# A change to a kernel

A Trainium2 kernel in raw Bass. Each change is traced through the code before it is run; then its result is given, and at the end why.

## The inputs

From the reference program:

~~~python
D_MODEL = 1024
BATCH = 1
SEQ = 1024
DEPTH = 2
CHUNK = 64
Q_BLOCK = 128
N_MIXERS = 2
N_DIFF_LAYERS = (DEPTH + N_MIXERS - 1) // N_MIXERS
N_MLA_LAYERS = DEPTH // N_MIXERS
DA_HEAD_DIM = 64
DA_HEADS = D_MODEL // (2 * DA_HEAD_DIM)
MLA_HEADS = 16
MLA_NOPE = 64
MLA_ROPE = 32
MLA_V = 64
MLA_Q_LORA = 512
MLA_KV_LORA = 256
ROPE_THETA = 10000.0
REL_BUCKETS = 32
REL_MAX_DIST = 128
D_FF = 4 * D_MODEL
DEEPNORM_ALPHA = (2 * DEPTH) ** 0.25
DEEPNORM_BETA = (8 * DEPTH) ** -0.25
LN_EPS = 1e-5
RMS_EPS = 1e-6
kernel_name = 'hybrid_diffattn_mla_deepnorm_adaln_encoder'
F32 = jnp.float32
~~~

The reference program's inputs, by name, type and shape:

~~~text
x: float32 [1, 1024, 1024]
c: float32 [1, 1024]
pos_offset: int32 [1]
ada_w: float32 [2, 1024, 6144]
ada_b: float32 [2, 6144]
ln_g: float32 [2, 2, 1024]
ln_b: float32 [2, 2, 1024]
rel_table: float32 [32, 8]
da_w_qkv: float32 [1, 1024, 3072]
da_w_o: float32 [1, 1024, 1024]
da_lam_q1: float32 [1, 64]
da_lam_k1: float32 [1, 64]
da_lam_q2: float32 [1, 64]
da_lam_k2: float32 [1, 64]
da_subln_w: float32 [1, 128]
mla_w_down: float32 [1, 1024, 800]
mla_q_norm_w: float32 [1, 512]
mla_w_uq: float32 [1, 512, 1536]
mla_kv_norm_w: float32 [1, 256]
mla_w_ukv: float32 [1, 256, 2048]
mla_w_o: float32 [1, 1024, 1024]
ffn_w1: float32 [2, 1024, 4096]
ffn_w2: float32 [2, 4096, 1024]
~~~

## The kernel

This version passes the check below. Parts that the changes do not touch are left out, as marked.

~~~python
import math
from contextlib import ExitStack
import concourse.bass as bass
from concourse import mybir
F32 = mybir.dt.float32
F32R = mybir.dt.float32r
I32 = mybir.dt.int32
ALU = mybir.AluOpType
ACT = mybir.ActivationFunctionType
P = 128
D = 1024
S = 1024
KT = D // P
HALF = 512
NH = S // HALF
NQ = S // P
DEPTH = 2
D_FF = 4 * D
CHUNK = 64
# ... lines 20 to 22 left out
NOPE, ROPE, VD = 64, 32, 64
# ... lines 24 to 30 left out
SCALE1 = (NOPE + ROPE) ** -0.5
MASKED = -1e30
# ... lines 33 to 55 left out
def rel_ranges():
    nb, exact = REL_BUCKETS // 2, REL_BUCKETS // 4
    def bucket(rel):
        n = abs(rel)
        if n >= exact:
            k = 0
            while k < exact - 1 and n ** exact >= exact ** exact * (REL_MAX_DIST // exact) ** (k + 1):
                k += 1
            n = exact + k
        return n + (nb if rel > 0 else 0)
    runs, start = [], -(S - 1)
    for r in range(-(S - 1), P + 1):
        if r == P or bucket(r) != bucket(start):
            runs.append((start, r, bucket(start)))
            start = r
    return runs
def encoder(nc, x, c, pos_offset, ada_w, ada_b, ln_g, ln_b, rel_table, w_qkv, w_o0, lq1, lk1, lq2,
            lk2, subln_w, w_down, q_norm_w, w_uq, kv_norm_w, w_ukv, w_o1, ffn_w1, ffn_w2, consts, out,
            o_d, z_d, bias_d, bias_t):
    ctx = ExitStack()
    with ctx:
        def sb(name, shape, dt=F32):
            return ctx.enter_context(nc.sbuf_tensor(name, shape, dt))
        def ps(name, cols):
            return ctx.enter_context(nc.psum_tensor(name, [P, cols], F32))
        def sem(name):
            return ctx.enter_context(nc.semaphore(name))
        U = sb("U", [P, 2, KT, S], F32R)
        X = sb("X", [P, KT, S])
        H = sb("H", [P, 16 * S], F32R)
        raw = sb("raw", [P, 2, KT * P])
        W = sb("W", [P, 2, 2, KT * P], F32R)
        ada = sb("ada", [P, 2, 2, BW])
        acc = sb("acc", [P, BW])
        tmp = sb("tmp", [P, 4, HALF])
        ostage = sb("ostage", [P, 2, PAIR], F32R)
        cst = sb("cst", [P, P + 2])
        ones = sb("ones", [P, P])
        mod = sb("mod", [P, DEPTH * 48])
        adab = sb("adab", [P, DEPTH * 48])
# ... lines 96 to 102 stand in the diff
        H_mlp = H[:, :].rearrange("p (a t s) -> p a t s", a=2, t=KT)
        def qs(p, comp): return H[:, (5 * p + comp) * S:(5 * p + comp + 1) * S]
        def ks(p, comp): return H[:, (5 * p + 2 + comp) * S:(5 * p + 3 + comp) * S]
        def kl(p): return H[:, (5 * p + 4) * S:(5 * p + 5) * S]
        V0 = H[:, 10 * S:12 * S].rearrange("p (a b e) -> p a b e", a=2, b=NQ)
        AT = H[:, 12 * S:16 * S].rearrange("p (a b q) -> p a b q", a=2, b=NQ)
        def q1(p, a): return H[:, (4 * p + a) * S:(4 * p + a + 1) * S]
        def k1(p, a): return H[:, (4 * p + 2 + a) * S:(4 * p + 3 + a) * S]
        V1 = H[:, 8 * S:9 * S].rearrange("p (b e) -> p b e", b=NQ)
        prob = [X[:, 0, :], X[:, 1, :]]
        diff = [X[:, 2, :], X[:, 3, :]]
        bias = [X[:, 4, :], X[:, 5, :]]
        vT = X[:, 6, :]
        osq, oraw, orstd, ofin = (X[:, 7, i * PAIR:(i + 1) * PAIR] for i in range(4))
        bvec = X[0:HEADS0, 6:8, :].rearrange("p a s -> p (a s)")[:, 0:bias_d.shape[1]]
        mask1, vT1, cosT, sinT = X[:, 2, :], X[:, 5, :], X[:, 6, :], X[:, 7, :]
        obot, osum = X[:, 4, 0:PAIR], X[:, 4, PAIR:2 * PAIR]
        ropeA, ropeB = tmp[:, 0, :], tmp[:, 1, :]
        KR = slice(NOPE, NOPE + ROPE)
        PA = [ps("PA0", HALF), ps("PA1", HALF)]
        SC = [ps("SC0", S), ps("SC1", S)]
        TB = ps("TB", HALF)
        VB = ps("VB", HALF)
        dense_bank = [PA[0][:, :], PA[1][:, :], SC[0][:, 0:HALF], SC[0][:, HALF:S]]
        mean = acc[:, :]
        eps_ln, eps_rms = st[:, 11:12], st[:, 12:13]
        MUB, VARB = SC[1][:, 0:HALF], SC[1][:, HALF:S]
        consts_in = sem("consts_in"); vecs_in = sem("vecs_in"); x_in = [sem("x_in0"), sem("x_in1")]; rel_in = sem("rel_in")
        w_in = [sem("w_in0"), sem("w_in1")]; w_hi = sem("w_hi"); w_lo = sem("w_lo");
        swap_in = [sem("swap_in0"), sem("swap_in1")]
        ada_in = [sem("ada_in0"), sem("ada_in1")]; ada_macs = sem("ada_macs")
        modp = sem("modp"); mod_done = sem("mod_done")
        d_ready = sem("d_ready"); d_evac = sem("d_evac"); relu_done = sem("relu_done"); h_hi = sem("h_hi")
        h_ready = sem("h_ready")
        ones_set = sem("ones_set"); vec_t = sem("vec_t"); vec_done = sem("vec_done")
        dve_seq = sem("dve_seq"); act_seq = sem("act_seq"); pool_seq = sem("pool_seq")
        lam_e = sem("lam_e"); lam_d = sem("lam_d"); lam_p = sem("lam_p"); lam_set = sem("lam_set")
        sig_e = sem("sig_e"); cact_set = sem("cact_set"); aff_set = sem("aff_set")
        bvec_set = sem("bvec_set"); bvec_out = sem("bvec_out"); bias_spread = sem("bias_spread")
        bias_in = [sem("bias_in0"), sem("bias_in1")]; bias_masked = sem("bias_masked")
# ... lines 143 to 148 left out
        pos_set = sem("pos_set"); rope_arg = sem("rope_arg"); rope_set = sem("rope_set")
        ln_l = sem("ln_l"); ln_m = sem("ln_m"); ln_f = sem("ln_f"); mask_set = sem("mask_set"); pos_in = sem("pos_in"); rn_l = sem("rn_l")
# ... lines 151 to 184 left out
        def _(sp):
            def load_slab(g0, hi, src, kt):
                slot = g0 % 2
                if g0 >= 2:
                    sp.wait_ge(w_lo, g0 + 2 * hi - 1)
                sp.dma_start(raw[:, slot, 0:kt * P].rearrange("p (t n) -> p t n", n=P), src)\
                    .then_inc(w_in[slot], 16)
            def qkv_slab(g0, hi, h, j):
                load_slab(g0, hi, w_src(w_qkv, j * KT + h, KT), KT)
            sp.dma_start(cst[:, :], consts).then_inc(consts_in, 16)
# ... lines 195 to 210 left out
            sp.dma_start(posi[:, :], pos_offset.rearrange("(o n) -> o n", o=1).to_broadcast([P, 1])).then_inc(pos_in, 16)
# ... lines 212 to 224 left out
            def store_o(l, h, pair, rows):
                s = HS[l]
                sp.wait_ge(s["o_lo"], 4 * h + pair + 1)
                sp.dma_start(o_d[bass.ds(rows * h, rows), :, pair * PAIR:(pair + 1) * PAIR],
                             ostage[0:rows, :, :].bitcast(F32)).then_inc(s["o_stored"], 16)
# ... lines 230 to 261 left out
            def wo_phase(l, w, g, slabs_loaded):
                rows = P if l == 0 else VD
# ... lines 264 to 300 left out
            def uq_slab(g0, hi, h):
                slot = g0 % 2
                sp.wait_ge(w_lo, g0 + 2 * hi - 1)
# ... lines 304 to 306 left out
                load_swapped(slot, QT, lambda src: head[:, :, bass.ds(h * 96 + NOPE + src, ROPE // 2)])
            def ukv_slab(g0, hi, h):
                load_slab(g0, hi, w_src(w_ukv, h, KVT), KVT)
# ... lines 310 to 313 left out
            def heads1(h0, i, last=False):
                h = h0 + 2 * i
                g0 = G_HEADS1 + 2 * h0
                final = last and h0 % 2
                if last and h0 % 2 == 0:
                    load_slab(g0 + 4, 2 * i, w_src(w_o1, 0, KT), KT)
                    load_slab(g0 + 5, 2 * i, w_src(w_o1, 1, KT), KT)
                elif not final:
                    uq_slab(g0 + 4, 2 * i, h + 2)
                    ukv_slab(g0 + 5, 2 * i, h + 2)
                if final:
                    sp.wait_ge(HS[1]["pj_ready"], 4 * HEADS1)
                    sp.wait_ge(HS[1]["o_stored"], 16 * 4 * (HEADS1 - 2))
                    load_o(1, 0, KT - 1)
                for pair in range(4):
                    store_o(1, h, pair, VD)
            with sp.Fori(0, HEADS1 // 2 - 1) as i:
                heads1(0, i)
                heads1(1, i)
            heads1(0, HEADS1 // 2 - 1, True)
            heads1(1, HEADS1 // 2 - 1, True)
            wo_phase(1, w_o1, G_WO1, 2)
            mlp_loads(1, G_MLP1)
            for n in range(KT * NH):
                hf, t = n // KT, n % KT
                sp.wait_ge(fin_e, n + 1)
                sp.dma_start(out[0, hf * HALF:(hf + 1) * HALF, t * P:(t + 1) * P]
                             .rearrange("(q p) d -> p q d", p=P),
                             tmp[:, 2 + n % 2, :].rearrange("p (q d) -> p q d", d=P)).then_inc(fin_out[n % 2], 16)
            for k in range(2):
                sp.wait_ge(fin_out[k], 16 * KT)
        @block.gpsimd
        def _(pool):
            own = Seq(pool, pool_seq)
            def ada_loads(l, b, nb):
                src = ada_w[l].rearrange("(t p) n -> p t n", p=P)
                for u in range(KT // 2):
                    if not (isinstance(nb, int) and 4 * nb + u < 2):
                        pool.wait_ge(ada_macs, 8 * nb + 2 * u - 2)
                    pool.dma_start(ada[:, u % 2, :, :],
                                   src[:, 2 * u:2 * u + 2, bass.ds(b * BW, BW)]).then_inc(ada_in[u % 2], 16)
# ... lines 355 to 362 stand in the diff
                                            lam[0:HEADS0, 4 + b:5 + b].to_broadcast([HEADS0, r1 - r0]))
            ins.then_inc(bvec_set, 1)
            ada_loads(0, 0, 0)
            with pool.Fori(1, 4) as b:
                ada_loads(0, b, b)
            pool.wait_ge(bvec_out, 16)
# ... lines 369 to 374 stand in the diff
                h = h0 + 2 * i
                if not (last and h0 % 2):
                    if not (isinstance(h, int) and h == 0):
                        pool.wait_ge(HS[0]["s_max"], 16 * h)
                    bias_load((h0 + 1) % 2, h + 1, (h0 + 1) // 2 + i)
                ada_loads(0, 4 + h, 4 + h)
            with pool.Fori(0, HEADS0 // 2 - 1) as i:
                heads0(0, i)
                heads0(1, i)
            heads0(0, HEADS0 // 2 - 1, True)
            heads0(1, HEADS0 // 2 - 1, True)
            with pool.Fori(0, BLOCKS) as b:
                ada_loads(1, b, BLOCKS + b)
            pool.wait_ge(zs_out, 16)
            pool.wait_ge(ln_u, KT * NH * 2)
            rows = lambda ap: ap[KR, :]
            both = lambda k: tmp[KR, k:k + 2, :].rearrange("p a s -> p (a s)")
            ang, t2, kk, shifted = rows(cosT), rows(sinT), both(2), both(0)
            own(nc.gpsimd.iota(ang, [[1, S]], base=0, channel_multiplier=0,
                               allow_small_or_imprecise_dtypes=True))
            pool.wait_ge(pos_set, 1)
            own(nc.gpsimd.tensor_scalar(ang, ang, st[KR, 15:16], cst[KR, P:P + 1], ALU.add, ALU.mult))
            two_pi = 2 * math.pi
            c1 = 201 / 32
            c2 = math.floor((two_pi - c1) * 2 ** 21) / 2 ** 21
            c3 = two_pi - c1 - c2
            magic = 1.5 * 2 ** 23
            for scale in (2048.0, 1.0):
                own(nc.gpsimd.tensor_scalar(kk, ang, 1 / (two_pi * scale), magic, ALU.mult, ALU.add))
                own(nc.gpsimd.tensor_scalar(kk, kk, -magic, scale, ALU.add, ALU.mult))
                for part in (c1, c2, c3):
                    own(nc.gpsimd.tensor_scalar(t2, kk, part, 1.0, ALU.mult, ALU.mult))
                    own(nc.gpsimd.tensor_tensor(ang, ang, t2, ALU.subtract))
            own(nc.gpsimd.tensor_scalar(shifted, ang, math.pi / 2, 1.0, ALU.add, ALU.mult))
            own(nc.gpsimd.tensor_scalar(kk, shifted, math.pi, -two_pi, ALU.is_gt, ALU.mult))
            own(nc.gpsimd.tensor_tensor(kk, shifted, kk, ALU.add))
            own(nc.gpsimd.tensor_scalar(kk, kk, PI_DOWN, -PI_DOWN, ALU.min, ALU.max))
            nc.gpsimd.tensor_scalar(ang, ang, PI_DOWN, -PI_DOWN, ALU.min, ALU.max).then_inc(rope_arg, 1)
            def rotate(n, hi, lo, m, done):
                cols = slice(n * HALF, (n + 1) * HALF)
# ... lines 415 to 423 stand in the diff
            for n in range(NH):
                rotate(n, k1(0, 0), k1(0, 1), (d_evac, 2 * (E_DOWN + QT + KVT) + n + 1), rope_done_k)
            pool.wait_ge(rope_done_k, NH)
            for a in range(2):
                nc.gpsimd.tensor_copy(k1(1, a)[KR, :], k1(0, a)[KR, :].bitcast(F32)).then_inc(k_dup, 1)
                pool.wait_ge(k_dup, a + 1)
            pool.wait_ge(cq_ready, 2 * (QT + KVT))
            nc.gpsimd.memset(mask1, 0.0).then_inc(mask_set, 1)
            pool.wait_ge(mask_set, 1)
            nc.gpsimd.memset(mask1[0:CHUNK, S - CHUNK:S], MASKED).then_inc(mask_set, 1)
            pool.wait_ge(mask_set, 2)
            def rope_q(p, h):
                for n in range(NH):
                    rotate(n, q1(p, 0), q1(p, 1), (HS[1]["r_in"], 2 * h + n + 1), HS[1]["rope_done"])
            per = 2 * 4
            own.enter()
            own.body(0, per)
            rope_q(0, 0)
            own.end_body()
            with pool.Fori(0, HEADS1 // 2 - 1) as i:
                for k in range(2):
                    own.body(2 * i + k + 1, per)
                    rope_q((k + 1) % 2, 2 * i + k + 1)
                    own.end_body()
            own.body(HEADS1 - 1, per)
            rope_q(1, HEADS1 - 1)
            own.end_body()
        @block.scalar
        def _(act):
            def split_hi(g0, hi, kt, products, count):
                slot = g0 % 2
                act.wait_ge(w_in[slot], 16 * (g0 // 2 + hi + 1))
                if products is not None:
                    act.wait_ge(products, count)
                nc.scalar.activation(W[:, slot, 0, 0:kt * P], raw[:, slot, 0:kt * P], ACT.Copy).then_inc(w_hi, 1)
            act.wait_ge(vec_done, 1)
            nc.scalar.activation(cact[:, :], vec[:, 0:KT], ACT.Exp, scale=-1.0).then_inc(sig_e, 1)
            act.wait_ge(lam_d, 1)
            nc.scalar.activation(lam[0:1, 0:2], lam[0:1, 0:2], ACT.Exp).then_inc(lam_e, 1)
            split_hi(0, 0, KT, None, 0)
            for n in range(KT * NH):
                t, hf = n // NH, n % NH
                cols = slice(hf * HALF, (hf + 1) * HALF)
                bank = (PA + [TB, VB])[n % 4]
# ... lines 468 to 474 left out
            def copy_qk(p, h, k, n0):
# ... lines 476 to 478 left out
                for comp in range(2):
                    src = PA[n0][comp * HD:(comp + 1) * HD, :]
                    for dst in ((comp,) if k == 0 else (comp, 1 - comp)):
                        out_ap = (qs if k == 0 else ks)(p, comp)[dst * HD:(dst + 1) * HD, cols]
# ... lines 483 to 494 left out
            def t_psum(nb):
                return TB[:, 0:nb * P].rearrange("p (b q) -> p b q", q=P)
            def exps(s, h, qi, comps, sc, dst):
                n = (qi + 1) * P
                act.wait_ge(s["nm_ready"], NQ * h + qi + 1)
                for comp in range(comps):
                    nc.scalar.activation(dst[comp][:, 0:n], dst[comp][:, 0:n], ACT.Exp, bias=st[:, 4 + comp:5 + comp],
                                         scale=sc, accum_out=st[:, 6 + comp:7 + comp]).then_inc(s["p_ready"], 1)
            def rms_of_pair(h, pair):
                act.wait_ge(a0["ms_ready"], 4 * h + pair + 1)
                nc.scalar.activation(orstd, VB[:, PAIR:2 * PAIR], ACT.Ln, scale=1.0 / (2 * HD), bias=eps_rms)\
# ... lines 506 to 508 left out
            def out_hi(s, h, pair, rows, src):
# ... lines 510 to 512 left out
                nc.scalar.activation(ostage[0:rows, 0, :], src, ACT.Copy).then_inc(s["o_hi"], 1)
            def heads0(h0, i, last=False):
# ... lines 515 to 517 left out
                for s in range(NQ + 1):
# ... lines 519 to 524 left out
                    if s < NQ:
# ... lines 526 to 535 left out
                    if s < NQ:
                        act.wait_ge(a0["a_raw"], NQ * h + s + 1)
                        n = (s + 1) * P
                        nc.scalar.activation(diff[s % 2][:, 0:n], diff[s % 2][:, 0:n], ACT.Copy, scale=st[:, 8:9])\
# ... lines 540 to 556 left out
                if proj:
                    copy_v(a0, 6, 4, h + 1, 1, PA[1][:, :], vT[:, HALF:S])
# ... lines 559 to 567 left out
            copy_v(a0, 6, 4, 0, 1, PA[1][:, :], vT[:, HALF:S])
# ... lines 569 to 579 left out
            def layer_norm(m, split):
                for hf in range(NH):
# ... lines 582 to 590 left out
                    nc.scalar.activation(tmp[:, 3, :], VARB, ACT.Ln, scale=1.0 / D, bias=eps_ln).then_inc(ln_l, 1)
                    act.wait_ge(ln_l, n + 1)
                    nc.scalar.activation(tmp[:, 3, :], tmp[:, 3, :], ACT.Exp, scale=-0.5).then_inc(ln_r, 1)
                    def hi_half(t):
                        act.wait_ge(ln_n, 4 * n + t // 2 + 1)
                        nc.scalar.activation(U[:, 0, t, cols], X[:, t, cols], ACT.Identity,
                                             scale=aff[:, A_G, t:t + 1], bias=aff[:, A_B, t:t + 1]).then_inc(ln_h, 1)
                    def residual(t):
                        act.wait_ge(ln_u, KT * n + t + 1)
                        nc.scalar.activation(X[:, t, cols], X[:, t, cols], ACT.Identity,
                                             scale=aff[:, A_AG, t:t + 1], bias=aff[:, A_AB, t:t + 1]).then_inc(ln_z, 1)
# ... lines 602 to 607 left out
                    else:
                        for t in range(KT):
# ... lines 610 to 612 left out
                            nc.scalar.activation(tmp[:, t % 2, :], X[:, t, cols], ACT.Identity,
                                                 scale=aff[:, A_G, t:t + 1], bias=aff[:, A_B, t:t + 1]).then_inc(fin_y, 1)
# ... lines 615 to 652 left out
            def split_uq(g0, hi, h, products, count):
                act.wait_ge(swap_in[1], 32 * h + 32)
                split_hi(g0, hi, QT, products, count)
# ... lines 656 to 667 left out
            kk = tmp[KR, 2:4, :].rearrange("p a s -> p (a s)")
            nc.scalar.activation(sinT[KR, :], cosT[KR, :], ACT.Sin, scale=cst[KR, P + 1:P + 2]).then_inc(rope_set, 1)
            act.wait_ge(rope_set, 1)
            nc.scalar.activation(cosT[KR, :], kk, ACT.Sin).then_inc(rope_set, 1)
            for hf in range(NH):
# ... lines 673 to 676 left out
                nc.scalar.activation(ropeA[KR, :], bank[KR, :], ACT.Copy)
                nc.scalar.activation(ropeB[KR, :], bank[96:96 + ROPE, :], ACT.Copy).then_inc(d_evac, 1)
            n = 0
            for hf in range(NH):
                cols = slice(hf * HALF, (hf + 1) * HALF)
                for k, (t0, t1) in enumerate(((0, QT), (QT, QT + KVT))):
                    for t in range(t0, t1):
                        if n == 0:
                            act.wait_ge(rope_set, 2)
# ... lines 686 to 692 left out
                    nc.scalar.activation(MUB, VARB, ACT.Ln, scale=1.0 / ((t1 - t0) * P), bias=eps_rms)\
# ... lines 694 to 700 left out
            def copy_piece(p, h, piece):
# ... lines 702 to 704 left out
                if piece < 2:
# ... lines 706 to 711 left out
                    nc.scalar.activation(ropeA[KR, :], PA[n0][KR, :], ACT.Copy)
                    nc.scalar.activation(ropeB[KR, :], PA[n0][96:96 + ROPE, :], ACT.Copy).then_inc(a1["r_in"], 1)
                    dst = q1(p, 0)
                else:
                    nc.scalar.activation(vT1[NOPE:P, cols], PA[n0][NOPE:P, :], ACT.Copy).then_inc(a1["v_evac"], 1)
                    dst = k1(p, 0)
                nc.scalar.activation(dst[0:NOPE, cols], PA[n0][0:NOPE, :], ACT.Copy).then_inc(a1["pj_hi"], 1)
            def heads1(h0, i, last=False):
# ... lines 720 to 722 left out
                for s in range(NQ + 1):
                    if s == 0:
                        copy_t(a1, 13 * h, V1[:, :, 0:VD], TB[:, :].rearrange("p (b e) -> p b e", e=VD))
# ... lines 726 to 728 left out
                    if s < NQ:
# ... lines 730 to 735 left out
                    if s < NQ:
                        act.wait_ge(a1["a_raw"], NQ * h + s + 1)
                        n = (s + 1) * P
                        nc.scalar.activation(prob[s % 2][:, 0:n], prob[s % 2][:, 0:n], ACT.Copy, scale=st[:, 8:9])\
                            .then_inc(a1["a_ready"], 1)
                    if s >= 3 and s % 2 == 1:
                        out_hi(a1, h, (s - 3) // 2, VD, osum[0:VD, :])
# ... lines 743 to 750 left out
                out_hi(a1, h, 3, VD, osum[0:VD, :])
            def out_bottom(h, pair):
                act.wait_ge(a1["o_ready"], 4 * h + pair + 1)
                nc.scalar.activation(obot[0:VD, :], VB[VD:P, 0:PAIR], ACT.Copy).then_inc(a1["o_sq"], 1)
            copy_piece(0, 0, 0)
            copy_piece(0, 0, 1)
            split_hi(G_HEADS1 + 1, 0, KVT, d_ready, 2 * (E_DOWN + DOWN_SLABS))
            copy_piece(0, 0, 2)
            copy_piece(0, 0, 3)
            with act.Fori(0, HEADS1 // 2 - 1) as i:
                heads1(0, i)
                heads1(1, i)
            heads1(0, HEADS1 // 2 - 1, True)
            heads1(1, HEADS1 // 2 - 1, True)
            wo_phase(G_WO1, E_WO1, a1["pj_ready"], 4 * HEADS1)
            layer_norm(2, True)
            mlp(1, G_MLP1, E_MLP1)
            layer_norm(3, False)
        @block.vector
        def _(dve):
            own = Seq(dve, dve_seq)
            def split_lo(g0, hi, kt):
                slot = g0 % 2
                dve.wait_ge(w_hi, g0 + 2 * hi + 1)
                nc.vector.tensor_tensor(W[:, slot, 1, 0:kt * P], raw[:, slot, 0:kt * P],
                                        W[:, slot, 0, 0:kt * P].bitcast(F32), ALU.subtract).then_inc(w_lo, 1)
            def ada_mac(nb, t):
                slot = (t // 2) % 2
                if t % 2 == 0:
                    dve.wait_ge(ada_in[slot], 32 * nb + 16 * (t // 4) + 16)
                src, by = ada[:, slot, t % 2, :], cact[:, t:t + 1]
                if t == 0:
                    dve.wait_ge(modp, nb)
                    ins = nc.vector.tensor_scalar(acc[:, :], src, by, None, ALU.mult)
                else:
                    dve.wait_ge(ada_macs, 8 * nb + t)
                    ins = nc.vector.scalar_tensor_tensor(acc[:, :], src, by, acc[:, :], ALU.mult, ALU.add)
                ins.then_inc(ada_macs, 1)
            def mod_add(nb, cols):
                dve.wait_ge(modp, nb + 1)
# ... lines 791 to 796 stand in the diff
            nc.vector.tensor_copy(vec[:, :], TB[:, 96:175]).then_inc(vec_done, 1)
            dve.wait_ge(vecs_in, 16 * 11)
            for k in range(2):
                q = tmp[0:1, 3, 2 * k * HD:(2 * k + 1) * HD]
                kk = tmp[0:1, 3, (2 * k + 1) * HD:(2 * k + 2) * HD]
                ins = nc.vector.tensor_tensor_reduce(out=acc[0:1, k * HD:(k + 1) * HD], in0=q, in1=kk, scale=1.0,
                                                     scalar=0.0, op0=ALU.mult, op1=ALU.add, accum_out=lam[0:1, k:k + 1])
            ins.then_inc(lam_d, 1)
            dve.wait_ge(sig_e, 1)
            own(nc.vector.tensor_scalar(cact[:, :], cact[:, :], 1.0, None, ALU.add))
            own(nc.vector.reciprocal(cact[:, :], cact[:, :]))
            own(nc.vector.tensor_tensor(cact[:, :], cact[:, :], vec[:, 0:KT], ALU.mult))
            dve.wait_ge(lam_e, 1)
            nc.vector.scalar_tensor_tensor(lam[0:1, 2:3], lam[0:1, 1:2], LAM_INIT, lam[0:1, 0:1],
                                           ALU.subtract, ALU.subtract).then_inc(lam_set, 1)
            dve.wait_ge(lam_p, 1)
            own(nc.vector.tensor_copy(lam[:, 3:4], VB[:, 0:1]))
            def block_cols(l, b):
                return bass.ds(l * 48 + 4 * b, 4)
            for t in range(KT):
                ada_mac(0, t)
            mod_add(0, block_cols(0, 0))
            with dve.Fori(1, 4) as b:
                for t in range(KT):
                    ada_mac(b, t)
                mod_add(b, block_cols(0, b))
            dve.wait_ge(mod_done, 4)
            own(nc.vector.tensor_scalar(aff[:, A_G, :], modv(0, 1), 1.0, None, ALU.add))
            own(nc.vector.tensor_scalar(aff[:, A_SUB, 0:1], vec[:, 72:73], 1.0 - LAM_INIT, None, ALU.mult))
            split_lo(0, 0, KT)
            def x_lo_half(n):
                t, cols = n // NH, slice(n % NH * HALF, (n % NH + 1) * HALF)
                dve.wait_ge(x_hi, n + 1)
                nc.vector.tensor_tensor(U[:, 1, t, cols], tmp[:, n % 2, :], U[:, 0, t, cols].bitcast(F32),
                                        ALU.subtract).then_inc(x_lo, 1)
            for n in range(KT * NH):
                t = n // NH
                dve.wait_ge(xt, n + 1)
                if n >= 2:
                    dve.wait_ge(x_lo, n - 1)
                nc.vector.tensor_scalar(tmp[:, n % 2, :], (PA + [TB, VB])[n % 4][:, 0:HALF], aff[:, A_G, t:t + 1],
                                        modv(0, 0)[:, t:t + 1], ALU.mult, ALU.add).then_inc(x_u, 1)
                if n:
                    x_lo_half(n - 1)
            x_lo_half(KT * NH - 1)
            def lo_t(s, ix, dst, src, hi_ap):
                dve.wait_ge(s["t_hi"], ix + 1)
                nc.vector.tensor_tensor(dst, src, hi_ap.bitcast(F32), ALU.subtract).then_inc(s["t_evac"], 1)
            def at_group(a, qi, part):
                b0, b1 = 4 * part, min(qi + 1, 4 * part + 4)
                off = (qi % 2) * P
                return AT[:, a, b0:b1, off:off + P], b1 - b0
            def lo_at(s, ix, qi, part):
                dst, nb = at_group(1, qi, part)
                lo_t(s, ix, dst, TB[:, 0:nb * P].rearrange("p (b q) -> p b q", q=P), at_group(0, qi, part)[0])
            def scores_max(s, h, qi, comps, banks, dst, add, sc):
                n = (qi + 1) * P
# ... lines 854 to 863 stand in the diff
                dve.wait_ge(s["s_max"], comps * (NQ * h + qi + 1))
                nc.vector.tensor_scalar(st[:, 4:4 + comps], st[:, 0:comps], -sc, None, ALU.mult)\
                    .then_inc(s["nm_ready"], 1)
            a0 = HS[0]
            def lo_qk(p, h, piece):
                k, n0 = piece // 2, piece % 2
                cols = slice(n0 * HALF, (n0 + 1) * HALF)
                dve.wait_ge(a0["pj_hi"], 4 * h + piece + 1)
                for comp in range(2):
                    own_rows = slice(comp * HD, (comp + 1) * HD)
                    src = PA[n0][own_rows, :]
                    if k == 0:
                        other = slice((1 - comp) * HD, (2 - comp) * HD)
                        ins = nc.vector.scalar_tensor_tensor(qs(p, comp)[other, cols], src, SCALE0,
                                                             qs(p, comp)[own_rows, cols].bitcast(F32),
                                                             ALU.mult, ALU.subtract)
                    else:
                        ins = nc.vector.tensor_tensor(kl(p)[own_rows, cols], src,
                                                      ks(p, comp)[own_rows, cols].bitcast(F32), ALU.subtract)
                ins.then_inc(a0["qk_evac"], 1)
            def out_lo(s, h, pair, rows, src):
                dve.wait_ge(s["o_hi"], 4 * h + pair + 1)
                nc.vector.tensor_tensor(ostage[0:rows, 1, :], src, ostage[0:rows, 0, :].bitcast(F32),
                                        ALU.subtract).then_inc(s["o_lo"], 1)
            def norm_out(h, pair):
                dve.wait_ge(a0["r_ready"], 4 * h + pair + 1)
                dve.wait_ge(a0["o_lo"], 4 * h + pair)
                nc.vector.scalar_tensor_tensor(ofin, oraw, aff[:, A_SUB, 0:1], orstd, ALU.mult, ALU.mult)\
                    .then_inc(a0["o_fin"], 1)
                dve.wait_ge(a0["o_fin"], 4 * h + pair + 1)
                out_lo(a0, h, pair, P, ofin)
            def heads0(h0, i, last=False):
                h, p = h0 + 2 * i, h0 % 2
                proj = not (last and h0 % 2)
                g0 = G_QKV + 3 * (h0 + 1)
                own.body(h, 2 * NQ)
                dve.wait_ge(bias_masked, h + 1)
                for s in range(NQ + 1):
                    if s == 0:
                        for part in range(2):
                            blocks = slice(4 * part, 4 * part + 4)
                            lo_t(a0, 14 * h + part, V0[:, 1, blocks, :], TB[:, :].rearrange("p (b q) -> p b q", q=P),
                                 V0[:, 0, blocks, :])
                    if s < NQ:
                        scores_max(a0, h, s, 2, SC, prob, bias[p], 1.0)
# ... lines 909 to 914 left out
                    if s < NQ:
                        n = (s + 1) * P
                        dve.wait_ge(a0["p_ready"], 2 * (NQ * h + s + 1))
                        own(nc.vector.reciprocal(st[:, 8:10], st[:, 6:8]))
                        own(nc.vector.scalar_tensor_tensor(st[:, 10:11], st[:, 6:7], lam[:, 3:4], st[:, 9:10],
                                                           ALU.mult, ALU.mult))
                        nc.vector.scalar_tensor_tensor(diff[s % 2][:, 0:n], prob[1][:, 0:n], st[:, 10:11],
                                                       prob[0][:, 0:n], ALU.mult, ALU.add).then_inc(a0["a_raw"], 1)
# ... lines 923 to 929 left out
                    if s == NQ:
# ... lines 931 to 946 left out
            def gate(l, k):
                own(nc.vector.tensor_scalar(aff[:, A_GATE, :], modv(l, k), 1.0, None, ALU.add))
            def affine(m):
# ... lines 950 to 958 left out
                own(nc.vector.tensor_scalar(aff[:, A_T, :], sc, 1.0, None, ALU.add))
                own(nc.vector.tensor_tensor(aff[:, A_G, :], aff[:, A_T, :], g, ALU.mult))
                own(nc.vector.tensor_tensor(aff[:, A_B, :], aff[:, A_T, :], b, ALU.mult))
                own(nc.vector.tensor_tensor(aff[:, A_B, :], aff[:, A_B, :], sh, ALU.add))
                own(nc.vector.tensor_scalar(aff[:, A_AG, :], g, ALPHA, None, ALU.mult))
                own(nc.vector.tensor_scalar(aff[:, A_AB, :], b, ALPHA, None, ALU.mult))
            def gated_add(g, k, ev, j, hf):
# ... lines 966 to 973 left out
                nc.vector.scalar_tensor_tensor(tile, dense_bank[2 * ((g + k) % 2) + hf], by, tile,
                                               ALU.mult, ALU.add).then_inc(d_evac, 1)
# ... lines 976 to 983 left out
            def layer_norm(m, split):
                affine(m)
                for hf in range(NH):
# ... lines 987 to 994 left out
                    own(nc.vector.tensor_tensor(tmp[:, :, :], X[:, 0:4, cols], X[:, 4:8, cols], ALU.add))
                    nc.vector.tensor_tensor(tmp[:, 0:2, :], tmp[:, 0:2, :], tmp[:, 2:4, :], ALU.add).then_inc(ln_s, 1)
# ... lines 997 to 999 left out
                    nc.vector.tensor_tensor(X[:, :, cols], X[:, :, cols],
                                            mean.unsqueeze(1).to_broadcast([P, KT, HALF]), ALU.subtract).then_inc(ln_d, 1)
                    for k in range(1, 4):
# ... lines 1003 to 1005 left out
                        nc.vector.tensor_tensor(tmp[:, 0:2, :], tmp[:, 0:2, :], tmp[:, 2:4, :], ALU.add).then_inc(ln_a, 1)
                    dve.wait_ge(ln_r, n + 1)
                    for k in range(4):
                        tiles = X[:, 2 * k:2 * k + 2, cols]
                        nc.vector.tensor_tensor(tiles, tiles, tmp[:, 3, :].unsqueeze(1).to_broadcast([P, 2, HALF]),
# ... lines 1011 to 1021 left out
                    def full(t):
# ... lines 1023 to 1025 left out
                        nc.vector.tensor_scalar(tmp[:, t % 2, :], X[:, t, cols], aff[:, A_G, t:t + 1],
                                                aff[:, A_B, t:t + 1], ALU.mult, ALU.add).then_inc(ln_f, 1)
# ... lines 1028 to 1091 left out
            nc.vector.tensor_copy(st[:, 15:16], posi[:, :]).then_inc(pos_set, 1)
# ... lines 1093 to 1107 left out
            def lo_piece(p, h, piece):
# ... lines 1109 to 1112 left out
                nc.vector.tensor_tensor(buf(p, 1)[0:NOPE, cols], PA[n0][0:NOPE, :],
                                        buf(p, 0)[0:NOPE, cols].bitcast(F32), ALU.subtract).then_inc(a1["qk_evac"], 1)
            def sum_out(h, pair):
                dve.wait_ge(a1["o_sq"], 4 * h + pair + 1)
                dve.wait_ge(a1["o_lo"], 4 * h + pair)
                nc.vector.tensor_tensor(osum[0:VD, :], VB[0:VD, 0:PAIR], obot[0:VD, :], ALU.add).then_inc(a1["o_fin"], 1)
                dve.wait_ge(a1["o_fin"], 4 * h + pair + 1)
                out_lo(a1, h, pair, VD, osum[0:VD, :])
            def heads1(h0, i, last=False):
# ... lines 1122 to 1124 left out
                for s in range(NQ + 1):
                    if s == 0:
                        lo_t(a1, 13 * h, V1[:, :, VD:P], TB[:, :].rearrange("p (b e) -> p b e", e=VD), V1[:, :, 0:VD])
                    if s < NQ:
# ... lines 1129 to 1135 left out
                    if s < NQ:
                        dve.wait_ge(a1["p_ready"], NQ * h + s + 1)
                        nc.vector.reciprocal(st[:, 8:9], st[:, 6:7]).then_inc(a1["a_raw"], 1)
# ... lines 1139 to 1152 left out
            dve.wait_ge(mask_set, 2)
# ... lines 1154 to 1163 left out
        def _(pe):
            mm = nc.tensor.matmul
            def product(bank, slot, moving, cols, kts, first, last):
                for kt in kts:
                    for a, b in SPLIT:
                        ins = mm(bank, W[:, slot, a, kt * P:(kt + 1) * P], moving(b, kt)[:, cols],
                                 start=kt == first and (a, b) == SPLIT[0], stop=kt == last and (a, b) == SPLIT[-1])
                return ins
            def transpose_to(out_ap, in_ap):
                n = in_ap.shape[0]
                r0 = 0 if n == P else (NOPE if n == P - NOPE else 0)
                return nc.tensor.transpose(out_ap, in_ap, ident[r0:r0 + n, r0:r0 + n])
            pe.wait_ge(consts_in, 16)
            pe.wait_ge(vecs_in, 16 * 11)
            transpose_to(TB[:, 0:96], tmp[0:96, 0, 0:P])
            transpose_to(TB[:, 96:175], tmp[0:79, 1, 0:P]).then_inc(vec_t, 1)
            pe.wait_ge(ones_set, 1)
            pe.wait_ge(lam_set, 1)
            mm(VB[:, 0:1], ones[0:1, :], lam[0:1, 2:3], start=True, stop=True).then_inc(lam_p, 1)
            def mod_block(nb):
                pe.wait_ge(ada_macs, 8 * nb + 8)
                for k in range(4):
                    ins = mm(VB[:, HALF - 4 + k:HALF - 3 + k], acc[:, k * P:(k + 1) * P], ones[:, 0:1],
# ... lines 1187 to 1191 left out
            for n in range(KT * NH):
                t, hf = n // NH, n % NH
                bank = (PA + [TB, VB])[n % 4]
# ... lines 1195 to 1206 left out
            def proj0(g0, hi, h, piece, part):
# ... lines 1208 to 1210 left out
                if part == 0:
                    pe.wait_ge(w_lo, g0 + j + 2 * hi + 1)
# ... lines 1213 to 1219 left out
            def at_groups(s, h, per, first, qi, part, src):
                b0, b1 = 4 * part, min(qi + 1, 4 * part + 4)
                ix = groups_before(qi, first) + part
                if part == 0:
                    pe.wait_ge(s["a_ready"], NQ * h + qi + 1)
                pe.wait_ge(s["t_evac"], per * h + ix)
                for b in range(b0, b1):
                    ins = transpose_to(TB[:, (b - b0) * P:(b - b0 + 1) * P], src[:, b * P:(b + 1) * P])
                ins.then_inc(s["t_ready"], 1)
            def value_product(s, h, per, first, pair, values, halves):
                last = 2 * pair + 1
                pe.wait_ge(s["t_evac"], per * h + groups_before(last + 1, first))
                for j in range(last + 1):
                    c0 = 0 if j < last else P
                    for n, (a, b) in enumerate(halves):
                        ins = mm(VB[:, c0:PAIR], values(a, j), AT[:, b, j, c0:PAIR], start=j == 0 and n == 0,
                                 stop=j == last and n == len(halves) - 1)
                ins.then_inc(s["o_ready"], 1)
            def scores0(h, p, s):
                q = slice(s * P, (s + 1) * P)
                n = (s + 1) * P
                for comp in range(2):
                    own_rows = slice(comp * HD, (comp + 1) * HD)
                    pe.wait_ge(a0["s_max"], 16 * h + (2 * s + comp - 1 if s else 0))
                    for c0 in range(0, n, HALF):
                        k = slice(c0, min(n, c0 + HALF))
                        mm(SC[comp][:, k], qs(p, comp)[:, q], ks(p, comp)[:, k], start=True, stop=False)
                        ins = mm(SC[comp][:, k], qs(p, comp)[own_rows, q], kl(p)[own_rows, k], start=False, stop=True)
                    ins.then_inc(a0["s_ready"], 1)
            def square_sum(h, pair):
                pe.wait_ge(a0["o_sq"], 4 * h + pair + 1)
                mm(VB[:, PAIR:2 * PAIR], ones[:, :], osq, start=True, stop=True).then_inc(a0["ms_ready"], 1)
            def heads0(h0, i, last=False):
# ... lines 1253 to 1256 left out
                for s in range(NQ + 1):
                    if s < NQ:
                        scores0(h, p, s)
                    if s == 0:
                        pe.wait_ge(a0["v_evac"], 2 * h + 2)
                        for part in range(2):
                            pe.wait_ge(a0["t_evac"], 14 * h + part)
                            for b in range(4):
                                ins = transpose_to(TB[:, b * P:(b + 1) * P], vT[:, (4 * part + b) * P:(4 * part + b + 1) * P])
# ... lines 1266 to 1276 left out
                    if s == NQ:
# ... lines 1278 to 1295 left out
            def dense(g0, hi, ev, moving, ready):
                pe.wait_ge(w_lo, g0 + 2 * hi + 1)
# ... lines 1298 to 1309 left out
            def sum_pair(bank):
                for k in range(2):
                    ins = mm(bank, ones[:, :], tmp[:, k, :], start=k == 0, stop=k == 1)
# ... lines 1313 to 1355 left out
            n = 0
            for hf in range(NH):
                for k, (t0, t1) in enumerate(((0, QT), (QT, QT + KVT))):
                    if n:
                        pe.wait_ge(rn_l, 2 * hf + k)
                    for t in range(t0, t1):
                        n += 1
                        pe.wait_ge(rn_q, n)
                        mm(VARB, ones[:, :], tmp[:, 2 + (n - 1) % 2, :], start=t == t0, stop=t == t1 - 1)\
                            .then_inc(rn_s, 1)
            a1 = HS[1]
            def proj1(g0, hi, h, piece):
                j, n0 = piece // 2, piece % 2
                cols = slice(n0 * HALF, (n0 + 1) * HALF)
                pe.wait_ge(w_lo, g0 + j + 2 * hi + 1)
                if not (isinstance(h, int) and h == 0 and piece < 2):
                    pe.wait_ge(a1["qk_evac"], 4 * h + piece - 1)
                t0, kts = ((0, QT), (QT, KVT))[j]
                product(PA[n0][:, :], (g0 + j) % 2, lambda b, kt: U[:, b, t0 + kt, :], cols, range(kts), 0, kts - 1)\
                    .then_inc(a1["pj_ready"], 1)
            def scores1(h, p, s):
                n = (s + 1) * P
                pe.wait_ge(a1["s_max"], NQ * h + max(0, s - 1))
                for c0 in range(0, n, HALF):
                    k = slice(c0, min(n, c0 + HALF))
                    for a, b in SPLIT:
                        ins = mm(SC[s % 2][:, k], q1(p, a)[0:96, s * P:(s + 1) * P], k1(p, b)[0:96, k],
                                 start=(a, b) == SPLIT[0], stop=(a, b) == SPLIT[-1])
                ins.then_inc(a1["s_ready"], 1)
            def heads1(h0, i, last=False):
                h, p = h0 + 2 * i, h0 % 2
                proj = not (last and h0 % 2)
                g0 = G_HEADS1 + 2 * (h0 + 1)
                pe.wait_ge(a1["qk_evac"], 4 * h + 4)
                pe.wait_ge(a1["rope_done"], 2 * h + 2)
                for s in range(NQ + 1):
                    if s < NQ:
                        scores1(h, p, s)
# ... lines 1394 to 1401 stand in the diff
                        at_groups(a1, h, 13, 1, s - 1, 0, prob[(s - 1) % 2])
                    if proj and 3 <= s < 7:
                        proj1(g0, 2 * i, h + 1, s - 3)
                    if s - 1 >= 4:
                        at_groups(a1, h, 13, 1, s - 1, 1, prob[(s - 1) % 2])
                    if s >= 2 and s % 2 == 0:
                        pair = s // 2 - 1
                        pe.wait_ge(a1["o_fin"], 4 * h + pair)
                        value_product(a1, h, 13, 1, pair, lambda a, j: V1[:, j, :], ((0, 1), (0, 0)))
            pe.wait_ge(cq_ready, 2 * (QT + KVT))
            for piece in range(4):
                proj1(G_HEADS1, 0, 0, piece)
            pe.wait_ge(k_dup, 2)
            with pe.Fori(0, HEADS1 // 2 - 1) as i:
                heads1(0, i)
                heads1(1, i)
            heads1(0, HEADS1 // 2 - 1, True)
            heads1(1, HEADS1 // 2 - 1, True)
            wo_phase(1, G_WO1, E_WO1)
            layer_norm(2, True)
            mlp(1, G_MLP1, E_MLP1)
            layer_norm(3, False)
INPUTS = ["x", "c", "pos_offset", "ada_w", "ada_b", "ln_g", "ln_b", "rel_table", "da_w_qkv", "da_w_o", "da_lam_q1",
          "da_lam_k1", "da_lam_q2", "da_lam_k2", "da_subln_w", "mla_w_down", "mla_q_norm_w", "mla_w_uq",
          "mla_kv_norm_w", "mla_w_ukv", "mla_w_o", "ffn_w1", "ffn_w2"]
SQUEEZED = {"da_w_qkv", "da_w_o", "mla_w_down", "mla_w_uq", "mla_w_ukv", "mla_w_o"}
def shape_constants():
    import numpy as np
    out = np.zeros((P, P + 2), np.float32)
    out[:, 0:P] = np.eye(P, dtype=np.float32)
    half = ROPE // 2
    inv = np.float32(10000.0) ** (-np.arange(half, dtype=np.float32) / np.float32(half))
    out[NOPE:NOPE + ROPE, P] = np.concatenate([inv, inv])
    out[NOPE:NOPE + half, P + 1] = -1.0
    out[NOPE + half:NOPE + ROPE, P + 1] = 1.0
    return out
def kernel(**inputs):
    import numpy as np
    import concourse.bacc as bacc
# ... lines 1441 to 1451 left out
    out = nc.dram_tensor("out_x", [1, S, D], F32, kind="ExternalOutput").ap()
    o_d = nc.dram_tensor("attention_out", [D, 2, S], F32, kind="Internal").ap()
    z_d = nc.dram_tensor("residual", [KT, P, S], F32, kind="Internal").ap()
    bias_d = nc.dram_tensor("bias_by_position", [HEADS0, S + P - 1], F32, kind="Internal").ap()
    bias_t = nc.dram_tensor("bias_by_query", [HEADS0, P, S], F32, kind="Internal").ap()
# ... lines 1457 to 1459 left out
~~~

## The check

Each version is built for the chip and then run in the instruction-level simulator with its race detector on. The run must end, and the outputs must be finite and agree with the reference within bounds. A version can fail by a data race, a semaphore race, a deadlock, NaN or inf, wrong values, a read of memory that it has not written, or a refusal by the build. The simulator fills memory that was never written with NaN and refuses most reads of bytes that still belong to an earlier tile.

## Change 1, to the kernel above

~~~diff
--- before.py
+++ after.py
@@ -96,7 +96,7 @@
         vec = sb("vec", [P, 79])
         cact = sb("cact", [P, KT])
         aff = sb("aff", [P, 7, KT])
-        st = sb("st", [P, 16])
+        st = sb("st", [P, 18])
         posi = sb("posi", [P, 1], I32)
         lam = sb("lam", [P, 4 + REL_BUCKETS])
         ident = cst[:, 0:P]
@@ -355,8 +355,9 @@
             def bias_load(p, h, k):
                 pool.dma_start(bias[p], bias_t[bass.ds(h, 1), :, :].rearrange("a p s -> (a p) s")).then_inc(bias_in[p], 16)
                 pool.wait_ge(bias_in[p], 16 * (k + 1))
-                pool.wait_ge(bias_spread, 16)
-                nc.gpsimd.memset(bias[p][0:CHUNK, S - CHUNK:S], MASKED).then_inc(bias_masked, 1)
+                masked = st[0:CHUNK, 13:14].to_broadcast([CHUNK, CHUNK])
+                nc.gpsimd.tensor_tensor(bias[p][0:CHUNK, S - CHUNK:S], masked, masked, ALU.max)\
+                    .then_inc(bias_masked, 1)
             pool.wait_ge(rel_in, 16)
             for n, (r0, r1, b) in enumerate(rel_ranges()):
                 ins = nc.gpsimd.tensor_copy(bvec[:, r0 + S - 1:r1 + S - 1],
@@ -369,6 +370,7 @@
             pool.dma_start(bias_t, bass.AP(tensor=bias_d.tensor, offset=P - 1,
                                            ap=[[bias_d.shape[1], HEADS0], [-1, P], [1, S]])).then_inc(bias_spread, 16)
             pool.wait_ge(bias_spread, 16)
+            pool.wait_ge(ones_set, 1)
             pool.wait_ge(xt, KT * NH)
             bias_load(0, 0, 0)
             def heads0(h0, i, last=False):
@@ -415,9 +417,8 @@
                 pool.wait_ge(m[0], m[1])
                 own(nc.gpsimd.tensor_tensor(rows(ropeA), rows(ropeA), rows(cosT)[:, cols], ALU.mult))
                 own(nc.gpsimd.tensor_tensor(rows(ropeB), rows(ropeB), rows(sinT)[:, cols], ALU.mult))
+                own(nc.gpsimd.tensor_tensor(hi[KR, cols], rows(ropeA), rows(ropeB), ALU.add))
                 own(nc.gpsimd.tensor_tensor(rows(ropeA), rows(ropeA), rows(ropeB), ALU.add))
-                pool.wait_ge(rope_set, 1)
-                own(nc.gpsimd.tensor_copy(hi[KR, cols], rows(ropeA)))
                 nc.gpsimd.tensor_tensor(lo[KR, cols], rows(ropeA), hi[KR, cols].bitcast(F32), ALU.subtract)\
                     .then_inc(done, 1)
             pool.wait_ge(rope_set, 1)
@@ -791,6 +792,7 @@
                 nc.vector.tensor_tensor(mod[:, cols], VB[:, HALF - 4:HALF], adab[:, cols], ALU.add).then_inc(mod_done, 1)
             own(nc.vector.memset(ones[:, :], 1.0))
             nc.vector.memset(st[:, 11:12], LN_EPS)
+            nc.vector.memset(st[:, 13:14], MASKED)
             nc.vector.memset(st[:, 12:13], RMS_EPS).then_inc(ones_set, 1)
             dve.wait_ge(vec_t, 1)
             nc.vector.tensor_copy(adab[:, :], TB[:, 0:96])
@@ -854,10 +856,7 @@
                 dve.wait_ge(s["a_raw"], NQ * h + qi)
                 for comp in range(comps):
                     dve.wait_ge(s["s_ready"], comps * (NQ * h + qi) + comp + 1)
-                    if comps == 2:
-                        dve.wait_ge(bias_spread, 16)
-                    else:
-                        dve.wait_ge(mask_set, 2)
+                    nc.vector.memset(st[:, 16 + comp:17 + comp], 0.0)
                     nc.vector.tensor_tensor_reduce(out=dst[comp][:, 0:n], in0=banks[comp][:, 0:n], in1=add[:, S - n:S],
                                                    scale=1.0, scalar=-3e38, op0=ALU.add, op1=ALU.max,
                                                    accum_out=st[:, comp:comp + 1]).then_inc(s["s_max"], 1)
@@ -1394,8 +1393,8 @@
                     if s == 0:
                         pe.wait_ge(a1["v_evac"], 2 * h + 2)
                         pe.wait_ge(a1["t_evac"], 13 * h)
-                        pe.wait_ge(consts_in, 16)
-                        for b in range(NQ):
+                        mm(TB[:, 0:VD], vT1[NOPE:P, 0:P], ident[NOPE:P, NOPE:P], start=True, stop=True)
+                        for b in range(1, NQ):
                             ins = transpose_to(TB[:, b * VD:(b + 1) * VD], vT1[NOPE:P, b * P:(b + 1) * P])
                         ins.then_inc(a1["t_ready"], 1)
                     if s >= 1:
~~~

### Trace

1. The hunks in order.
- `st` grows from `[P, 16]` to `[P, 18]`.
- `bias_load` drops `pool.wait_ge(bias_spread, 16)`. Its Pool memset of `bias[p][0:64, 960:1024]` becomes a Pool `tensor_tensor` max of two broadcasts of `st[0:64, 13:14]`.
- Pool gains `pool.wait_ge(ones_set, 1)` before the first `bias_load`.
- `rotate` writes `hi[KR, cols]` by an add instead of a copy, before `ropeA` is overwritten, and drops an inner `rope_set` wait.
- DVE gains a memset of `st[:, 13:14]` to MASKED ahead of the memset that increments `ones_set`.
- `scores_max` drops its waits on `bias_spread` and `mask_set` and gains a memset of `st[:, 16+comp]`.
- PE `heads1` drops the `consts_in` wait, and block 0 of the V transpose becomes a plain matmul into `TB[:, 0:64]`.

2. Space. `BW` is 512, since `acc` is read in four `P` columns, and `PAIR` is 256. Bytes per partition: U 65536, X 32768, H 65536, raw 8192, W 16384, ada 8192, acc 2048, tmp 8192, ostage 2048, cst 520, ones 512, mod 384, adab 384, vec 316, cact 32, aff 224, st 72, posi 4, lam 144. The total is 211488. The Trainium skill's SBUF page gives about 208 KiB usable, which is 212992. About 1500 bytes remain, and the growth is 8 bytes, or 32 if the column count is padded. It fits.

3. Who writes `st[:, 13:14]` before Pool reads it? DVE runs `memset(st[:, 13:14], MASKED)` and then `memset(st[:, 12:13], RMS_EPS).then_inc(ones_set, 1)`. The increment sits on the later instruction. The PSUM page of the Trainium skill calls the VectorE queue strict FIFO and says an increment attached to an engine instruction fires on its completion. One-column memsets of equal shape drain in order, so `ones_set >= 1` covers column 13. Pool waits for it before `bias_load(0, 0, 0)`, and every later `bias_load` is behind that on the same sequencer.

4. Does anything overwrite column 13 later? Printed uses of `st` are 0:2, 4:8, 8:11, 11, 12 and 15. The new memsets take 16 and 17. Some lines are left out, so an unseen use of 13 cannot be excluded; no printed line makes one.

5. Is the new Pool instruction legal and right? Both inputs and the output are SBUF fp32, and Pool never touches PSUM here. `[64,1]` broadcast to `[64,64]` matches the output `[0:64, 960:1024]`. max(-1e30, -1e30) is -1e30, the memset's value. Each Q7 core reads and writes its own partitions. The bias DMA is waited for by `bias_in[p]` at `16 * (k + 1)` just before, so the mask lands after the load. `bias_masked` still gets one increment per head.

6. Does the dropped `bias_spread` wait matter? Pool waits `bias_spread, 16` directly after issuing the `bias_t` DMA and before any `bias_load`. The semaphore is never seen to be lowered. For head 0, head 1 and head 7 the order already holds.

7. `rotate`, first trip, n = 0. Own-wrapped: A = A·cos, B = B·sin, hi = A+B, A = A+B. That is four, as before (mult, mult, add, copy). `per = 2 * 4` with two rotates per head stays 8, so the `own.body` bases agree for head 0, a middle head and head 15. The body of `Seq` is not printed; both orders use it identically.

8. Is a value lost in the swap? hi reads the products before `ropeA` becomes the sum, and the own step separates that read from the overwrite. hi is stored as F32R from the same fp32 sum that the copy rounded, and `lo = ropeA - hi` then gives the same remainder. Both writes precede `.then_inc(done, 1)`, which PE (via `rope_done`) and the `k_dup` copies wait on.

9. The dropped inner `rope_set, 1` wait: `pool.wait_ge(rope_set, 1)` stands just after the definition, before any call. The cosine is the second `rope_set` increment, so does its Activation have an order with Pool's read of `cosT`? The removed wait asked only for 1, so it never supplied that. The order comes from `d_evac`: Activation issues the cosine before the `ropeA`/`ropeB` copies that increment `d_evac`, and it is strict FIFO. Pool waits on `m` before reading.

10. `scores_max`. For heads0, `dve.wait_ge(bias_masked, h + 1)` precedes the loop; `bias_masked` is incremented after the spread and the load, so it is stronger than the removed wait. For heads1, `dve.wait_ge(mask_set, 2)` is printed after the definition of `heads1`, ahead of its loops as far as the printed lines show. Both removed waits are covered.

11. The added memset writes `st[:, 16]` at comp 0 and `st[:, 17]` at comp 1, inside 18 columns. Nobody reads them. Is the repeated write ordered? Between visits DVE waits for `s_max` to reach `comps * (NQ * h + qi + 1)`, incremented by a reduce behind the memset in the same FIFO. It has no semaphore, so no count moves. The `s_ready` wait stands before it, and the reduce is behind both, so the score read still follows PE.

12. PE block 0: `mm(TB[:, 0:VD], vT1[NOPE:P, 0:P], ident[NOPE:P, NOPE:P], start=True, stop=True)`. The stationary operand is [64,128] and the moving one [64,64]; lhsT.T @ rhs is [128,64], matching `TB[:, 0:64]`. `ident` rows and columns 64:128 form the identity, so the output is the transpose of `vT1`. Both operands are fp32 and start at partition 64, the same row tile as the transposes after it. `transpose_to` with n = 64 also picks r0 = 64.

13. Could `start=True` hurt the bank? It clears written-bits in `TB`, not data, and no group is open there; for a head after the first, `t_evac >= 13 * h` shows the former content was read out. Blocks 1 to 7 write columns 64:512, so block 0 stays. Any residue of fp32 multiplication by one would be far below the bounds. `ins` is block 7's transpose; PE completes matmuls in program order, so `t_ready` covers block 0.

14. The dropped `consts_in` wait: PE's stream begins with `pe.wait_ge(consts_in, 16)`, so `cst` has landed. `vT1` is guarded by `v_evac >= 2 * h + 2`.

15. Weighing. No hunk leaves an open path. The riskiest new access is Pool's read of `st[:, 13:14]`, closed by `pool.wait_ge(ones_set, 1)` and the FIFO order of the DVE memsets; an unseen use of column 13 is the remaining doubt. Next is the plain matmul among transposes, closed by the disjoint columns of `TB`. The forecast is that the version passes.

Verdict before the run: it passes the check (chance of passing: 88 in 100).

### Result

The version was refused by the build.

~~~text
AssertionError: tensor_tensor on nc.gpsimd: max with in0 dt.float32, in1 dt.float32 and out dt.float32 has no Pool-engine datapath: with a floating-point out the Pool engine runs only pow, or add, subtract and mult on floating-point inputs (neuron-cc: NCC_IBIR766 "the Pool engine only supports pow/add/subtract/mult for float TensorTensor", or NCC_IXCG966 / NCC_IXCG083 when in0 is a 32- or 64-bit integer); use nc.vector.tensor_tensor
  line 1456, in kernel: encoder(nc, *args, out, o_d, z_d, bias_d, bias_t)
  line 345, in encoder: @block.gpsimd
  line 375, in _: bias_load(0, 0, 0)
  line 359, in bias_load: nc.gpsimd.tensor_tensor(bias[p][0:CHUNK, S - CHUNK:S], masked, masked, ALU.max)\
~~~

## Trying a fix

The message says that `tensor_tensor` on `nc.gpsimd` has no datapath for max with float32 in0, in1 and out; on floating-point inputs it allows add, subtract and mult, besides pow. Line 375, `bias_load(0, 0, 0)`, reaches line 359, where the change replaced the Pool memset with `ALU.max` of `masked` and itself. Step 5 of the trace checked memory, shapes and value, but not the operation. The repair has to supply MASKED through an allowed operation. Adding two copies of MASKED would give -2e30, so column 13 takes `MASKED / 2` and Pool adds it to itself: halving and doubling are exact in float32, which returns the old value. The suggested VectorE would move the write off Pool. Every other printed Pool `tensor_tensor` uses mult, add or subtract.

~~~diff
--- before.py
+++ after.py
@@ -357,5 +357,5 @@
                 pool.wait_ge(bias_in[p], 16 * (k + 1))
                 masked = st[0:CHUNK, 13:14].to_broadcast([CHUNK, CHUNK])
-                nc.gpsimd.tensor_tensor(bias[p][0:CHUNK, S - CHUNK:S], masked, masked, ALU.max)\
+                nc.gpsimd.tensor_tensor(bias[p][0:CHUNK, S - CHUNK:S], masked, masked, ALU.add)\
                     .then_inc(bias_masked, 1)
             pool.wait_ge(rel_in, 16)
@@ -793,5 +793,5 @@
             own(nc.vector.memset(ones[:, :], 1.0))
             nc.vector.memset(st[:, 11:12], LN_EPS)
-            nc.vector.memset(st[:, 13:14], MASKED)
+            nc.vector.memset(st[:, 13:14], MASKED / 2)
             nc.vector.memset(st[:, 12:13], RMS_EPS).then_inc(ones_set, 1)
             dve.wait_ge(vec_t, 1)
~~~

Float32 add is on the message's allowed list, and the sum is the former mask value. Semaphore counts, operand ranges and the space total stay as they were; `ones_set` still orders the column write before Pool's read. The build stopped early, so a later fault could have been hidden: an unseen use of column 13, or the plain matmul into `TB`. Neither shows in the printed lines, so a pass is likely. Chance of passing: 87 in 100.

The patched version passed the check.

The run confirms that the build accepts the float add and that the whole version, with the change's other hunks, passes; it was not run on a chip. The patch cures the fault for the check and adds no wait. It gives up only the max and the full MASKED in column 13. A Pool `tensor_copy` from the broadcast, as in the `bvec` fill, is another possible mend if column 13 holds the full `MASKED`; it is untested. Neither hunk was tested alone.

## Why change 1 failed

The rule that decides the case comes from the message: with a floating-point output, the ALU operation of a Pool `tensor_tensor` must be one that the engine runs on such inputs. Both inputs and the output here are float because `sb` defaults to `F32` for `st`, which gives the inputs, and for `X`, of which the output's `bias[p]` is a slice. Before the change these lines used a Pool `memset`, which takes no ALU operation, so the rule did not touch them.

On a chip. The build refuses this version, so no program exists and nothing reaches a chip.

The trace in hindsight. Step 5 went wrong. It asked "Is the new Pool instruction legal and right?" and answered with memory, dtype, shape and the arithmetic of max. The operation was never checked against the engine; it was assumed that any ALU operation is open to a Pool `tensor_tensor`.

The printed code gave a warning. Every printed Pool `tensor_tensor` of the passing kernel uses `ALU.mult`, `ALU.add` or `ALU.subtract`. On Pool, `ALU.min`, `ALU.max` and `ALU.is_gt` appear there only in `tensor_scalar`, a different instruction. That pattern does not prove the rule, but it marks `ALU.max` with two tensor inputs as a form without precedent in the printed lines, which is where doubt belonged.

Step 15 then ranked the read of `st[:, 13:14]` as the riskiest new access by its ordering and a possible unseen use of column 13, and its forecast of a pass was wrong. The ordering argument of step 3 concerns a different matter from the refusal, and the patched version passes with that ordering unchanged.

To carry over. When a change moves work to a Pool `tensor_tensor`, check the ALU operation together with the dtypes: with a float output only pow, or add, subtract and mult on float inputs, are accepted. A max used in a Pool `tensor_scalar` does not license it in `tensor_tensor`.
